# A change to a kernel

A Trainium2 kernel in raw Bass. Each change is traced through the code before it is run; then its result is given, and at the end why.

## The inputs

From the reference program:

~~~python
D_MODEL = 1024
BATCH = 1
SEQ = 512
DEPTH = 1
PLE_DIM = 256
D_FF = 2816
MLA_HEADS = 8
MLA_NOPE = 64
MLA_ROPE = 32
MLA_QK = MLA_NOPE + MLA_ROPE
MLA_V = 64
MLA_Q_RANK = 256
MLA_KV_RANK = 128
ROPE_THETA = 10000.0
DIFF_HEADS = 4
DIFF_QK = 64
DIFF_V = 2 * DIFF_QK
MIX_WIDTH = MLA_HEADS * MLA_V + DIFF_HEADS * DIFF_V
IN_SIZES = (MLA_Q_RANK, MLA_KV_RANK, MLA_ROPE,
            DIFF_HEADS * 2 * DIFF_QK, DIFF_HEADS * 2 * DIFF_QK, DIFF_HEADS * DIFF_V)
N_IN = sum(IN_SIZES)
IN_OFFSETS = [int(v) for v in np.cumsum(IN_SIZES)[:-1]]
Q_BLOCK = 128
EPS = 1e-6
CHUNK = 64
N_META = 16
HEAD_DIM = 64
ROPE_DIM = HEAD_DIM // 4
ROPE_THETA_2 = 500000.0
SB_HEADS = 8
DSA_HEADS = 8
KV_LATENT = 128
NOPE_DIM = HEAD_DIM - ROPE_DIM
IDX_HEADS = 8
IDX_DIM = 64
TOPK_MAX = 256
N_GROUPS = 4
EXP_PER_GROUP = 8
N_EXPERTS = N_GROUPS * EXP_PER_GROUP
TOP_E = 2
D_EXPERT = 512
EXPERT_BLOCK = 128
NORM_EPS = 1e-6
SB_W = SB_HEADS * HEAD_DIM
DSA_W = DSA_HEADS * HEAD_DIM
def setup_inputs(seed=0):
    out = dict(first_inputs(seed))
    for name, value in second_inputs(seed + 1).items():
        if name != "x":
            out[name + "_2"] = value
    return out
def setup_inputs(seed=0):
    import zlib
    import numpy as np
    out = dict(_drawn_inputs(seed))
    spreads = {}
    factors = {'g_ffn1': 2.9,
     'g_q_lat': 8.0,
     'g_kv_lat': 4.904,
     'g_mla_q': 8.0,
     'g_mla_k': 7.337,
     'g_diff_q': 3.609,
     'g_diff_k': 3.032,
     'g_diff_sub': 3.057,
     'g_ffn2': 3.96,
     'g_ple_in': 6.951,
     'b_ple_gate': 6.067,
     'g_ple_out': 3.373,
     'norm_mix_g_2': 3.454,
     'b_group_2': 48.168,
     'b_router_2': 41.064,
     'norm_final_g_2': 8.1,
     'norm_ffn_g_2': 8.0}
    for name, (base, spread) in spreads.items():
        noise = np.random.default_rng([zlib.crc32(name.encode()), seed]).standard_normal(out[name].shape)
        drawn = base * np.exp(spread * noise) if base else spread * noise
        out[name] = __import__('jax').numpy.asarray(drawn.astype(out[name].dtype))
    for name, factor in factors.items():
        out[name] = (out[name] * factor).astype(out[name].dtype)
    return out
~~~

## The kernel

This version passes the check below. Parts that the changes do not touch are left out, as marked.

~~~python
from contextlib import ExitStack
import numpy as np
import concourse.bass as bass
from concourse import mybir
from concourse.bass import ds
F32 = mybir.dt.float32
I32 = mybir.dt.int32
U32 = mybir.dt.uint32
ALU = mybir.AluOpType
ACT = mybir.ActivationFunctionType
AX = mybir.AxisListType.X
P = 128
D = 1024
PROJ2_STAGE = 8
KD = D // P
S1 = 512
META = 16
S2 = S1 + META
FF = 2816
FT = FF // P
TOK_TILES = [(0, 128), (128, 128), (256, 128), (384, 128), (512, 16)]
# ... lines 22 to 29 left out
EXPERTS, GROUPS, PER_GROUP, DE = 32, 4, 8, 512
ROWS = P // 2
BASE = EXPERTS // 2
SPILL = (2 * S2 - EXPERTS) // ROWS
PAIRS = BASE + SPILL
class Geometry:
    def __init__(self, tokens, cuts):
        self.T, self.cuts, self.n = tokens, cuts, tokens // cuts
    def psum(self, PS, bank, lo=0, hi=P):
# ... lines 39 to 41 left out
    def row(self, ap):
# ... lines 43 to 45 left out
    def matmul(self, nc, PS, bank, lhsT, rhs, start, stop, lo=0, m=P):
        for c in range(self.cuts):
            last = nc.tensor.matmul(PS[lo:lo + m, bank + c, 0:self.n], lhsT,
                                    rhs[:, c * self.n:(c + 1) * self.n], start=start, stop=stop)
        return last
# ... lines 51 to 55 left out
    def after(self, k=1):
# ... lines 57 to 74 left out
SHAPE_CONSTS = (("ident", P), ("tri", P), ("before", P), ("strict", P), ("negdiag", P), ("bd64", P), ("bd32", P),
# ... lines 76 to 95 left out
def constants():
# ... lines 97 to 137 left out
    rowid = [np.where(t < S2, t - (2 - j) * S2, 0).reshape(5, P).T for j in range(2)]
# ... lines 139 to 146 left out
    small = np.concatenate([c.pop("c_" + n) for n, _ in SHAPE_CONSTS], axis=1)
    c["shape_consts"] = small
    return c
def program(nc, I, out, dbg=None, stop=99):
    ctx = ExitStack()
    with ctx:
        HT0, XN0, WS0, CONST0 = 0, 4224, 8448, 14592
        WORK0, WORDS = 16512, 53200
        M = ctx.enter_context(nc.sbuf_tensor("M", [P, WORDS], F32))
        PS = ctx.enter_context(nc.psum_tensor("PS", [P, 8, 512], F32))
        def at(off, *shape, rows=(0, P), dt=None):
            size = int(np.prod(shape))
            assert off + size <= WORDS, (off, size)
            ap = M[rows[0]:rows[1], off:off + size]
            if dt is not None:
                ap = ap.bitcast(dt)
            if len(shape) == 2:
                return ap.rearrange("p (a b) -> p a b", b=shape[1])
            if len(shape) == 3:
                return ap.rearrange("p (a b c) -> p a b c", b=shape[1], c=shape[2])
            return ap
# ... lines 168 to 178 left out
        C = {n: const(w) for n, w in SHAPE_CONSTS}
# ... lines 180 to 182 left out
        ident = C["ident"]
# ... lines 184 to 188 left out
        stage_done = sem("stage_done")
        w_ready = [sem(f"w_ready{s}") for s in range(2)]
        w_used = [sem(f"w_used{s}") for s in range(2)]
        out_done = sem("out_done")
        WORKERS = 4
        stage_no = {}
        def stage(eng, name):
            n = stage_no[name] = stage_no.get(name, 0) + 1
            eng.drain().then_inc(stage_done, 1)
            eng.wait_ge(stage_done, WORKERS * n)
# ... lines 199 to 202 left out
        def bc(ap, n):
            return ap.unsqueeze(len(ap.shape)).to_broadcast(list(ap.shape) + [n])
        def over(ap, a):
            return ap.unsqueeze(1).to_broadcast([ap.shape[0], a, ap.shape[1]])
        def sems(*names):
            return [sem(n) for n in names]
# ... lines 209 to 216 left out
        def after(e, s, k=1):
# ... lines 218 to 225 left out
        def norm_front_act(act, src, squares, ready, lo=0):
# ... lines 227 to 229 left out
        def norm_front_pool(pool, squares):
            base = count("pool", sq_ready)
# ... lines 232 to 244 left out
        def norm_pe(pe, G, squares=None):
# ... lines 246 to 253 left out
        def norm_act(act, G, src, squares=None):
# ... lines 255 to 264 left out
        def norm_dve(dve, G, src, gain, dest=None, signal=True):
            dest = xnT if dest is None else dest
# ... lines 267 to 283 left out
        def residual_pe(pe, tiles, rhs, row_ready=None, ready_at=0):
            ring, base = rings["pe"], count("pe", acc_free)
# ... lines 286 to 298 left out
        def residual_dve(dve, scale):
            ring = rings["dve"]
            with dve.Fori(0, KD // 2) as i:
                for k in range(2):
                    s, ready, use = ring.looped(i, k)
                    dve.wait_ge(w_used[s], use + 1)
                    row = h1[:, ds(i * 2 + k, 1), :]
# ... lines 306 to 308 left out
        HALF = S1 // 2
# ... lines 310 to 327 left out
        MATS = 2 * FPAIRS + len(DOWN_CHUNKS)
# ... lines 329 to 338 left out
        def loads_of(rnd, m):
            whole, rest = divmod(MATS, 3)
# ... lines 341 to 413 left out
        def ffn_sp(sp, gate, up, down):
# ... lines 415 to 418 left out
            for m in range(MATS):
# ... lines 420 to 426 left out
                else:
                    j, q = DOWN_CHUNKS[m - 2 * FPAIRS]
                    lo, n = DOWN_PARTS[q]
                    rows = I[down].rearrange("(a p) n -> p a n", p=P)[:, 2 * lo:2 * (lo + n), 2 * P * j:2 * P * (j + 1)]
# ... lines 431 to 549 left out
        def weight_sums(dve, rnd, m):
# ... lines 551 to 556 left out
            A = lambda mt, k: raw_part(m, k, mt)
            nc.vector.tensor_tensor(wsum(m, "S1"), A(1, 0), A(1, 1), ALU.add).then_inc(weights_summed, 1)
            nc.vector.tensor_tensor(wsum(m, "S3"), A(0, 0), A(1, 0), ALU.subtract).then_inc(weights_summed, 1)
            dve.drain()
            nc.vector.tensor_tensor(wsum(m, "S2"), wsum(m, "S1"), A(0, 0), ALU.subtract).then_inc(weights_summed, 1)
            dve.drain()
            nc.vector.tensor_tensor(wsum(m, "S4"), A(0, 1), wsum(m, "S2"), ALU.subtract).then_inc(weights_summed, 1)
        def ffn_dve(dve, norm):
# ... lines 565 to 639 left out
            for t, (j, q) in enumerate(DOWN_CHUNKS):
# ... lines 641 to 648 left out
                row = [[h1[:, 2 * j + mt, HALF * n:HALF * n + HALF] for n in range(2)] for mt in range(2)]
# ... lines 650 to 699 left out
        SQ, RS = at(WORK0 + 19456, 4, S1), at(WORK0 + 21504, 4, S1)
# ... lines 701 to 765 left out
                            last = nc.tensor.matmul(PS[:, bank, :], WQ[:, a, job["lo"]:job["lo"] + P], qlat[:, a, :],
                                                    start=a == 0, stop=a == 1)
                    else:
                        last = nc.tensor.matmul(PS[:, bank, :], WKV[:, job["lo"]:job["lo"] + P], kvlat, start=True,
                                                stop=True)
# ... lines 771 to 825 left out
        def proj1_act(act):
# ... lines 827 to 850 left out
            def roots(r):
# ... lines 852 to 861 left out
                for k in range(2):
                    rs = RS[:, 2 * (r % 2) + k, :]
# ... lines 864 to 1059 left out
        def diff_heads_pe(pe):
            def scores(n):
# ... lines 1062 to 1064 left out
                for m in range(2):
                    rows = slice(64 * m, 64 * m + 64)
# ... lines 1067 to 1129 left out
        def diff_heads_dve(dve):
# ... lines 1131 to 1140 left out
            def combined(n):
                first, second = slice(2 * n, 2 * n + 1), slice(2 * n + 1, 2 * n + 2)
# ... lines 1143 to 1203 left out
        def mix1_act(act):
# ... lines 1205 to 1210 left out
            rows = after("act", acc_free, KD) - KD
# ... lines 1212 to 1229 left out
        def ple_act(act):
# ... lines 1231 to 1233 left out
            rows = after("act", acc_free, KD) - KD
# ... lines 1235 to 1249 left out
        def ple_dve(dve):
            ring = rings["dve"]
            norm_dve(dve, G1, h1, g["g_ple_in"])
            with dve.Fori(0, KD // 2) as i:
                for k in range(2):
                    dve.wait_ge(pgate_ready, i * 2 + (k + 1))
                    row = h1[:, ds(i * 2 + k, 1), :]
# ... lines 1257 to 1282 left out
        HN = at(WORK0 + 13472, 5, D)
# ... lines 1284 to 1331 left out
        tails_set, = sems("tails_set")
        def proj2_pool(pool):
# ... lines 1334 to 1336 left out
            nc.gpsimd.tensor_copy(CKM.rearrange("p (h m) -> p h m", h=8), over(CKV[:, 0:META], 8)).then_inc(tails_set, 1)
# ... lines 1338 to 1340 left out
        def proj2_pe(pe):
# ... lines 1342 to 1356 left out
            with pe.Fori(0, 4) as i:
# ... lines 1358 to 1364 left out
                for k in range(2):
                    pe.wait_ge(r_x, i * 2 + (k + 1))
                    G2.matmul(nc, PS, 4 + 2 * k, C["rot64"], R1[:, k, :], True, True).then_inc(r_rot, 1)
# ... lines 1368 to 1374 left out
            for k in range(2):
                pe.wait_ge(r_x, 8 + k + 1)
                G2.matmul(nc, PS, 4 + 2 * k, C["rot64"], R1[:, k, :], True, True).then_inc(r_rot, 1)
# ... lines 1378 to 1411 left out
            for pair in range(4):
                pe.wait_ge(b_free, pair + 1)
                G2.matmul(nc, PS, 4 + 2 * (pair % 2), WUK[:, pair * P:(pair + 1) * P], CKV, True, True).then_inc(b_ready, 1)
        def proj2_act(act):
# ... lines 1416 to 1424 left out
            with act.Fori(0, 4) as i:
                for k in range(2):
                    s, ready, use = ring.looped(i, k)
                    act.wait_ge(w_used[s], use + 1)
                    nc.scalar.activation(G2.row(R1[:, k, :]), G2.psum(PS, 2 * k), ACT.Copy).then_inc(r_x, 1)
# ... lines 1430 to 1434 left out
            nc.scalar.activation(G2.row(R1[64:P, 0, :]), G2.psum(PS, 0, 64, P), ACT.Copy).then_inc(r_x, 1)
            act.wait_ge(ck_ready, 2)
            nc.scalar.activation(G2.row(R1[:, 1, :]), G2.psum(PS, 2), ACT.Copy).then_inc(r_x, 1)
            act.wait_ge(ck_ready, 3)
            nc.scalar.activation(G2.row(CKV), G2.psum(PS, 0), ACT.Copy).then_inc(ck_out, 1)
# ... lines 1440 to 1443 left out
            for w, dest, n in jobs:
                k = after("act", v2_ready)
                act.wait_ge(v2_ready, k)
                if w < P and n == 256:
                    nc.scalar.activation(dest[:, 0:P], PS[0:w, 2 + (k - 1) % 2, 0:P], ACT.Copy)
                    nc.scalar.activation(dest[:, P:n], PS[32:32 + w, 2 + (k - 1) % 2, 0:P], ACT.Copy).then_inc(v2_free, 1)
                    continue
                nc.scalar.activation(dest, PS[0:w, 2 + (k - 1) % 2, 0:n], ACT.Copy).then_inc(v2_free, 1)
        def rope2_dve(dve, k, wait, dest):
# ... lines 1453 to 1459 left out
        def proj2_dve(dve):
# ... lines 1461 to 1471 left out
            for pair in range(4):
                dve.wait_ge(b_ready, pair + 1)
# ... lines 1474 to 1480 left out
        x_s, x_r, x_acc = sems("x_s", "x_r", "x_acc")
# ... lines 1482 to 1489 left out
        t_z, t_ln, t_sp, t_zc, t_a, t_av, t_ofree, t_sum = sems("t_z", "t_ln", "t_sp", "t_zc", "t_a", "t_av",
# ... lines 1491 to 1507 left out
        CHUNKS = [(j, pair, c) for j in range(5) for pair in range(4) for c in range(1 if KEYS[j] <= 512 else 2)]
# ... lines 1509 to 1529 left out
        def stick_pe(pe):
            def z(u):
                if u >= 2:
                    pe.wait_ge(t_a, u - 1)
                if u == 0:
                    for k in range(2):
                        rows = slice(64 * k, 64 * k + 64)
# ... lines 1537 to 1547 left out
                for k in range(2):
                    rows = slice(64 * k, 64 * k + 64)
# ... lines 1550 to 1601 left out
            def scores(c):
                j, pair, part = CHUNKS[c]
# ... lines 1604 to 1606 left out
                for k in range(2):
                    rows = slice(64 * k, 64 * k + 64)
# ... lines 1609 to 1621 left out
        def stick_act(act):
# ... lines 1623 to 1632 left out
            def weights(u):
                act.wait_ge(t_zc, u + 1)
                if u == 0:
                    nc.scalar.activation(AT4[0:META], zbanks(0), ACT.Exp).then_inc(t_a, 1)
# ... lines 1637 to 1640 left out
                nc.scalar.activation(AT[u % 3][:, 0:2 * n].rearrange("p (k n) -> p k n", k=2), zbanks(u),
                                     ACT.Exp).then_inc(t_a, 1)
            def positive(c):
                j, pair, part = CHUNKS[c]
# ... lines 1645 to 1665 left out
        def select_dve(dve):
            for j in range(5):
# ... lines 1668 to 1672 left out
                for h in range(8):
                    n = 4 * j + h // 2
                    yield select_step(j, 1 + h)
                    dve.wait_ge(x_r, sum(1 for cj, pair, _ in CHUNKS if 4 * cj + pair <= n))
# ... lines 1677 to 1715 left out
        e_s, e_x, e_p, e_pt, e_copied, e_av, e_os, e_pm = sems("e_s", "e_x", "e_p", "e_pt", "e_copied", "e_av",
# ... lines 1717 to 1747 left out
        def dsa_pe(pe):
            def scores_of_two(p):
                pair = (2 * p, 2 * p + 1)
# ... lines 1751 to 1754 left out
                if j < 4:
                    for part in range(1 if j < 3 else 2):
                        for n in pair:
                            h, bank = E_UNITS[n][1], main_bank(n)
                            rows = slice(64 * (h % 2), 64 * (h % 2) + 64)
# ... lines 1760 to 1770 left out
                for m in range(4):
                    for part in range(2):
                        for n in pair:
                            h, bank = E_UNITS[n][1], main_bank(n)
                            rows, to = slice(64 * h, 64 * h + 64), slice(32 * m, 32 * m + 32)
# ... lines 1776 to 1860 left out
        def dsa_pool(pool):
            for j in range(4):
# ... lines 1863 to 1865 left out
                nc.gpsimd.tensor_copy(PM[:, j % 2, :].rearrange("p (h m) -> p h m", h=8),
                                      PX[j % 2][:, :, 0:META]).then_inc(e_pm, 1)
# ... lines 1868 to 1872 left out
        def dsa_dve(dve):
# ... lines 1874 to 1879 left out
            def turned(what, dest, source):
                dve.wait_ge(e_pt, SLOT[what] + 1)
                nc.vector.tensor_copy(dest, source).then_inc(e_copied, 1)
            def out_rows(j):
# ... lines 1884 to 1888 left out
                nc.vector.tensor_tensor(OS[:, j % 2, 0:heads * 64].rearrange("p (h d) -> p h d", h=heads),
                                        PS[:, 6 + j % 2, 0:heads * 64].rearrange("p (h d) -> p h d", h=heads),
                                        bc(RSUM[:, n0:n0 + heads], 64), ALU.mult).then_inc(e_os, 1)
# ... lines 1892 to 1958 left out
        def gates_sp(sp):
# ... lines 1960 to 1962 left out
            sp.dma_start(slot(s, 0, KD, 2 * P), W2[:, :, OFF["ga"]:OFF["ga"] + 2 * P]).then_inc(w_ready[s], 16)
# ... lines 1964 to 1981 left out
        def early_gate_act(act):
            s, ready, use = rings["act"].chunk()
            for t in range(2):
# ... lines 1985 to 1990 left out
                nc.scalar.activation(G2.row(GA0[:, t, :]), G2.psum(PS, 2 * t), ACT.Copy).then_inc(t_ofree, 1)
# ... lines 1992 to 2068 left out
        def gates_dve(dve):
            ring = rings["dve"]
            places = [ring.chunk()] + [ring.chunk(1 if n == READY else 2) for n in range(len(UNITS))]
            def weight_sum(n, c, name):
                s = places[n + 1][0]
                A = lambda mt, k: graw(s, c, k, mt)
# ... lines 2075 to 2094 left out
            def tokens_summed_up(n, c, k):
# ... lines 2096 to 2098 left out
                nc.vector.tensor_tensor(token_sum(n, c, k), a, b, ALU.subtract).then_inc(tokens_summed, 1)
# ... lines 2100 to 2113 left out
            for n, (i, side) in enumerate(UNITS):
# ... lines 2115 to 2119 left out
                def added(dest, a, b):
                    nc.vector.tensor_tensor(dest, a, b, ALU.add).then_inc(block_taken, 1)
# ... lines 2122 to 2176 left out
        wo_in, hn_ready, hn_free = sems("wo_in", "hn_ready", "hn_free")
# ... lines 2178 to 2180 left out
        rw_in, ss_set, rs5, un_ready, u_stored = sems("rw_in", "ss_set", "rs5", "un_ready", "u_stored")
        ut_ready, ut_out, lg_ready = sems("ut_ready", "ut_out", "lg_ready")
        def out_pe(pe):
# ... lines 2184 to 2195 left out
            def rows(n, lo, half):
# ... lines 2197 to 2238 left out
        def out_act(act):
            nc.scalar.preload_act_table_set(LN)
            act.wait_ge(ss_set, 1)
            act.dma_start(u_dram[S2:S2 + 1, :], CMP[0:1, 0:D]).then_inc(u_stored, 16)
# ... lines 2243 to 2246 left out
            for n, (k, t, half) in enumerate(HN_JOBS):
# ... lines 2248 to 2265 left out
                nc.scalar.activation(C5["rs"][0:w, t:t + 1], C5["rs"][0:w, t:t + 1], ACT.Exp, scale=-0.5).then_inc(rs5, 1)
# ... lines 2267 to 2286 left out
                nc.vector.scalar_tensor_tensor(UN[0:w, t, :], HN[0:w, t, :], C5["rs"][0:w, t:t + 1], GROW[0:w],
                                               ALU.mult, ALU.mult).then_inc(un_ready, 1)
# ... lines 2289 to 2291 left out
        def mix2_sp(sp):
            proj2_sp(sp)
            gates_sp(sp)
            sp.wait_ge(stage_done, WORKERS * (PROJ2_STAGE + 2))
            sp.dma_start(WO, I["w_o_2"].rearrange("(a p) n -> p a n", p=P)).then_inc(wo_in, 16)
# ... lines 2297 to 2322 left out
        RG0 = WS0
        XT_, HH, HTT = at(RG0, D), at(RG0 + 2048, S1), at(RG0 + 3072, S1)
        SG2, GROW = at(RG0 + 4096, S1), at(RG0 + 5120, D)
        XG, YO = at(HT0, D), at(HT0 + 2048, D)
# ... lines 2327 to 2329 left out
        W2B = [at(WORK0 + 4096 * k, 4, D) for k in range(2)]
# ... lines 2331 to 2338 left out
        def small(*shape, dt=None):
            n = int(np.prod(shape))
            sc0[0] += n
            assert sc0[0] <= WORDS
            return at(sc0[0] - n, *shape, dt=dt)
        LG = small(5, 36)
        OHG, GE = small(5, 4), small(5, 4)
        EL, EL2, OH1, OH2 = small(5, 8), small(5, 8), small(5, 8), small(5, 8)
        T96, E12 = at(RG0 + 4096, 2, 5, 32), at(RG0 + 4416, 2, 5, 32)
        T48, ES, EARLIER = T96[:, 0], at(RG0 + 4736, 6, 32), at(RG0 + 5120, 10, 32)
# ... lines 2349 to 2368 stand in the diff
            "x_tp", "x_cp", "h_one", "h_done", "h_silu", "h_mul", "h_tp", "h_cp", "y_done", "y_cp")
        comb_in, frs, fout = [sem(f"comb_in{t}") for t in range(5)], sem("frs"), sem("fout")
        gfin_in, rows_stored, y_zeroed = sems("gfin_in", "rows_stored", "y_zeroed")
        hsum = sem("hsum")
        ZERO = at(WORK0 + 35328, D // 4)
        def zero_rows_pool(pool):
            nc.gpsimd.memset(ZERO, 0.0)
            pool.drain()
            pool.dma_start(y_dram.rearrange("(c r) (k d) -> (r k) c d", r=32, k=4),
                           ZERO.unsqueeze(1).to_broadcast([P, 2 * S2 // 32, D // 4])).then_inc(y_zeroed, 16)
            pool.wait_ge(y_zeroed, 16)
        def route_sp(sp):
            sp.wait_ge(stage_done, WORKERS * (PROJ2_STAGE + 3))
            sp.dma_start(GROW, I["norm_ffn_g_2"].to_broadcast([P, D])).then_inc(rw_in, 16)
# ... lines 2383 to 2406 stand in the diff
                return ins
            tt, ts_, stt = nc.vector.tensor_tensor, nc.vector.tensor_scalar, nc.vector.scalar_tensor_tensor
            dve.wait_ge(lg_ready, 5)
            for t, (lo, w) in enumerate(TOK_TILES):
                tt(LG[0:w, t, :], PS[0:w, 6, 36 * t:36 * t + 36], g["router_bias"][0:w], ALU.add)
            nc.vector.memset(ES[:, 5, :], 0.0)
            dve.drain()
            G, EG = LG[:, :, 0:4], LG[:, :, 4:36].rearrange("p t (g e) -> p t g e", g=4)
# ... lines 2415 to 2424 left out
            first_best(EL, C5["m1"], C["g8"], 8, OH1)
            then(stt(EL2, OH1, -BIG, EL, ALU.mult, ALU.add))
            first_best(EL2, C5["m2"], C["g8"], 8, OH2)
            then(tt(OHG, OHG, bc(C["valid"], 4), ALU.mult))
            for j, oh in enumerate((OH1, OH2)):
                tt(E12[:, j].rearrange("p t (g e) -> p t g e", g=4), OHG.unsqueeze(3).to_broadcast([P, 5, 4, 8]),
# ... lines 2431 to 2437 stand in the diff
                return nc.vector.reduce_sum(by_choice(C10[name]), T96, axis=AX)
            def by_choice(column):
                return column.rearrange("p (j t) -> p j t", j=2)
            flat96 = T96.rearrange("p j t e -> p (j t) e")
            then(per_expert("pair", C["pair0"]))
            then(per_expert("half", C["half0"]))
            ts_(C10["step"], C10["pair"], -1.0, float(BASE - 1), ALU.mult, ALU.add)
            then(stt(C10["eid"], C10["half"], float(BASE) / ROWS, C10["pair"], ALU.mult, ALU.add))
            tt(EARLIER, over(C["iota"][:, 0:32], 10), bc(C10["eid"], 32), ALU.is_lt)
# ... lines 2447 to 2453 stand in the diff
            nc.vector.reduce_sum(by_choice(C10["rank"]), T96, axis=AX)
            then(nc.vector.reduce_sum(NOV, n256, axis=AX))
            tt(q80, bc(C10["rank"], 8), over(STEP64, 10), ALU.is_ge)
            then(tt(flat96, EARLIER, over(NOV, 10), ALU.mult))
            nc.vector.reduce_sum(C10["q"], q80, axis=AX)
            then(nc.vector.reduce_sum(by_choice(C10["ob"]), T96, axis=AX))
# ... lines 2460 to 2463 left out
            then(tt(C10["ob"], C10["ob"], C10["step"], ALU.add))
            tt(C10["in"], C10["in"], C10["half"], ALU.add)
            then(stt(C10["ob"], C10["q"], 0.0, C10["ob"], ALU.is_gt, ALU.mult))
            then(tt(C10["pair"], C10["pair"], C10["ob"], ALU.add))
            for j in range(2):
                B = BH[:, j, :].rearrange("p (t s) -> p t s", t=5)
# ... lines 2470 to 2484 stand in the diff
            then(nc.vector.reciprocal(C5["den"], C5["den"]))
            then(tt(C5["ga1"], C5["gsum"], C5["den"], ALU.mult))
            tt(C5["ga2"], C5["ga1"], C5["ex"], ALU.mult)
            then(nc.vector.tensor_copy(BE[0], NOV))
            cur = 0
            for s in (1, 2, 4, 8, 16):
# ... lines 2491 to 2494 left out
            cmp3 = CMP[:, 384:384 + 32 * SPILL].rearrange("p (b e) -> p b e", e=32)
            ts_(PAIRS_F[:, 0:1], ends[:, 31:32], float(BASE), None, ALU.add)
            ts_(PAIRS_F[:, 1:2], ends[:, 31:32], 1.0, None, ALU.add)
            then(tt(cmp3, over(ends, SPILL), bc(C["iota"][:, 0:SPILL], 32), ALU.is_le))
            nc.vector.tensor_copy(PAIRS_I, PAIRS_F)
            for k in range(2):
# ... lines 2501 to 2507 stand in the diff
        def experts_sp(sp):
            def up_weights(experts):
                for part in range(2):
                    tiles = slice(part * KD // 2, (part + 1) * KD // 2)
# ... lines 2512 to 2517 stand in the diff
            def others(i, experts):
# ... lines 2519 to 2526 stand in the diff
                others(i, (i, i + BASE))
            gate_weights(0, (0, BASE))
# ... lines 2529 to 2536 stand in the diff
                pair(i * 2 + 1, 0)
# ... lines 2538 to 2544 stand in the diff
                sp.wait_ge(h_one, i + (BASE - 1))
                gate_weights(0, experts)
                others(i + (BASE - 1), experts)
        def expert(name, e, tiles):
            w = I[name][e:e + 1] if isinstance(e, int) else I[name][ds(e, 1)]
            return w.rearrange("o (p a) n -> p (o a) n", p=P)
# ... lines 2551 to 2558 left out
        def scatter_rows(pool, b):
            nc.gpsimd.tensor_copy(IDY, YT[:, ds(b, 1)])
            pool.drain()
            nc.gpsimd.indirect_dma_start(
                out=y_dram, out_offset=bass.IndirectOffsetOnAxis(ap=IDY.bitcast(U32), axis=0), in_=YO, in_offset=None,
                bounds_check=2 * S2 - 1, oob_is_err=False).then_inc(y_st, 16)
        def first_rows_pool(pool):
            pool.wait_ge(u_stored, 96)
            pool.wait_ge(rows_named, 1)
            gather_rows(pool, 0)
        def experts_pool(pool):
            pairs = pairs_of(pool)
            pool.wait_ge(x_tp, 2)
            gather_rows(pool, 1)
            with pool.Fori(2, pairs) as i:
                pool.wait_ge(x_tp, i + 1)
# ... lines 2575 to 2585 stand in the diff
                for a in range(KD):
                    last = nc.tensor.transpose(PS[:, a // 4, (a % 4) * P:(a % 4) * P + P],
                                               XG.rearrange("t (p c) -> t c p", c=KD)[:, a, :], ident)
                last.then_inc(x_tp, 1)
            def both(bank, wide, weights, a, start, stop):
                for k in range(2):
# ... lines 2592 to 2606 left out
                last.then_inc(h_done, 1)
            def w2(i):
                pe.wait_ge(h_mul, i + 2)
                for a in range(4):
                    last = nc.tensor.transpose(PS[:, 4, a * P:(a + 1) * P],
                                               HH.rearrange("t (p c) -> t c p", c=4)[:, a, :], ident)
# ... lines 2613 to 2621 stand in the diff
            transpose_rows(16)
            with pe.Fori(0, AHEAD // 2) as i:
                for c in range(2):
                    w1_w3(i * 2 + c, c, i * 32 + 32)
                    transpose_rows(i * 32 + (16 * c + 32))
                    w2(i * 2 + c)
            rest = pe.value_load(PAIRS_I[0:1, 1:2], min_val=1, max_val=SPILL + 1)
            with pe.Fori(0, rest) as i:
                w1_w3(i + AHEAD, 0, i * 32 + (16 * AHEAD + 32))
# ... lines 2631 to 2638 stand in the diff
            def rows_out():
                nc.scalar.activation(YO.rearrange("p (c n) -> p c n", c=2), PS[:, 5:7, :], ACT.Copy).then_inc(y_cp, 1)
            act.wait_ge(h_one, 1)
            nc.scalar.activation(SG2, PS[:, 2, :], ACT.Silu).then_inc(h_silu, 1)
            act.wait_ge(y_done, 1)
            rows_out()
            with act.Fori(1, pairs) as i:
                act.wait_ge(h_one, i + 1)
                nc.scalar.activation(SG2, PS[:, 2, :], ACT.Silu).then_inc(h_silu, 1)
                act.wait_ge(y_done, i + 1)
                act.wait_ge(y_st, i * 16)
                rows_out()
        def experts_dve(dve):
            def rows_in(n):
                dve.wait_ge(x_tp, n + 1)
                nc.vector.tensor_copy(XT_.rearrange("p (c n) -> p c n", c=2), PS[:, 0:2, :]).then_inc(x_cp, 1)
            def hidden(i):
                dve.wait_ge(h_silu, i + 1)
                dve.wait_ge(h_done, i + 1)
                nc.vector.tensor_tensor(HH, SG2, PS[:, 3, :], ALU.mult).then_inc(h_mul, 1)
            def turned(i):
                dve.wait_ge(h_tp, i + 1)
                nc.vector.tensor_copy(HTT, PS[:, 4, :]).then_inc(h_cp, 1)
            rows_in(1)
            with dve.Fori(0, pairs_of(dve) - 1) as i:
                hidden(i)
# ... lines 2665 to 2690 stand in the diff
            nc.scalar.preload_act_table_set(LN_EXP)
            for t, (lo, w) in enumerate(TOK_TILES):
                act.wait_ge(hsum, t + 1)
                nc.scalar.activation(JUNK[0:w], HN[0:w, t, :], ACT.Square, accum_out=C5["ss"][0:w, t:t + 1])
                act.drain()
                nc.scalar.activation(C5["rs"][0:w, t:t + 1], C5["ss"][0:w, t:t + 1], ACT.Ln, bias=eps_col[0:w],
                                     scale=1.0 / D)
# ... lines 2698 to 2733 stand in the diff
        CONSTS_IN = 48
        @block.gpsimd
        def _(pool):
            stage(pool, "pool")
            after("pool", sq_ready, KD)
            if stop > 1:
# ... lines 2740 to 2785 left out
        def _(sp):
# ... lines 2787 to 2789 left out
            sp.dma_start(at(CONST0, SHAPE_COLS), I["shape_consts"]).then_inc(consts_in, 16)
            sp.dma_start(hT[:, :, 0:META], I["meta_columns"]).then_inc(consts_in, 16)
            sp.dma_start(at(GAIN0, GAIN_COLS), I["gain_columns"]).then_inc(consts_in, 16)
# ... lines 2793 to 2798 left out
            if dbg is not None:
                sp.wait_ge(stage_done, WORKERS * stage_no["pool"])
                dbg(sp, out_done, dict(M=M))
            else:
                sp.wait_ge(out_done, 16 * OUT_DMAS)
VIEWS = ("p",)
def kernel(**inputs):
# ... lines 2806 to 2809 left out
    I = {n: nc.dram_tensor(n, a.shape, F32, kind="ExternalInput").ap() for n, a in arrays.items()}
# ... lines 2811 to 2827 left out
~~~

## The check

Each version is built for the chip and then run in the instruction-level simulator with its race detector on. The run must end, and the outputs must be finite and agree with the reference within bounds. A version can fail by a data race, a semaphore race, a deadlock, NaN or inf, wrong values, a read of memory that it has not written, or a refusal by the build. The simulator fills memory that was never written with NaN and refuses most reads of bytes that still belong to an earlier tile. The race detector takes semaphore waits and drains, with what follows from them, as order. Queue order serves between TensorE's matmuls and transposes, except in the row-tile case below; on another engine it does not order a compute instruction's write after an earlier compute instruction's read, whatever the distance. It also counts as data races, when nothing orders them, two engines on one PSUM bank and 32-partition quadrant, reads included; two matmuls from different row tiles of one tiling mode into one bank and quadrant; and two Pool instructions in which different Q7 cores both read or both write the same 16 partitions, the cores being counted from each operand's start partition. A wait on an engine's compute instruction covers its earlier compute instructions. Most reads of SBUF or PSUM bytes last written under another tensor's name are refused, padding included.

## Change 1, to the kernel above

~~~diff
--- before.py
+++ after.py
@@ -2349,20 +2349,25 @@
         NOV = small(32)
         BE = [small(32), small(32)]
         C5 = {n: small(5) for n in ("gmax", "gsum", "mx", "m1", "m2", "ex", "den", "ga1", "ga2", "ss", "rs")}
-        C10 = {n: small(10) for n in ("rank", "pair", "half", "ob", "q", "in", "eid", "step")}
+        C10 = {n: small(10) for n in ("rank", "pair", "half", "ob", "q", "in", "eid", "step", "last")}
+        LAST_PAIR = small(1)
         STEP64 = small(8)
         BT, YT, SECOND = small(PAIRS, dt=I32), small(PAIRS, dt=I32), small(PAIRS)
         EBF, EBI, PAIRS_F, PAIRS_I = small(2, SPILL + 1), small(2, SPILL + 1, dt=I32), small(2), small(2, dt=I32)
         IDX, IDY = small(1, dt=I32), small(1, dt=I32)
-        CG = [at(WORK0 + 18592 + 1024 * n, D) for n in range(10)]
-        GFIN = at(XN0, D)
+        CG = [at(base + 2 * D * n, 2, D) for base in (XN0, WORK0 + 8192) for n in range(2)]
+        CG4 = [at(HT0 + 3072, D), at(WORK0 + 12288, D)]
+        GFIN = GROW
+        LAST_SLOTS = [at(HT0 + 1024 + P * n, P) for n in range(8)] + [at(RG0 + 1024 + 640 + P * n, P) for n in range(2)]
+        LAST_GATES = at(RG0 + 1024, S2)
         u_dram = nc.dram_tensor("u_rows", (S2 + 1, D), F32, kind="Internal").ap()
         y_dram = nc.dram_tensor("expert_rows", (2 * S2, D), F32, kind="Internal").ap()
-        ge_in, ge_out, ex_in, ex_out = sems("ge_in", "ge_out", "ex_in", "ex_out")
-        e_onehot, e_counted, slots_ready, buf_ready, rows_named = sems("e_onehot", "e_counted", "slots_ready", "buf_ready",
-                                                                       "rows_named")
+        choice_in, choice_out = sems("choice_in", "choice_out")
+        routing_given, routing_made, rows_named = sems("routing_given", "routing_made", "rows_named")
+        last_gates, last_added = sems("last_gates", "last_added")
         w1_in = [sem(f"w1_in{c}") for c in range(2)]
-        w3_in0, w3_in1, w2_in = sems("w3_in0", "w3_in1", "w2_in")
+        w3_in0, w3_in1, w2_in0, w2_in1 = sems("w3_in0", "w3_in1", "w2_in0", "w2_in1")
+        w2_in = (w2_in0, w2_in1)
         w3_in = (w3_in0, w3_in1)
         g_in, y_st = sems("g_in", "y_st")
         x_tp, x_cp, h_one, h_done, h_silu, h_mul, h_tp, h_cp, y_done, y_cp = sems(
@@ -2383,24 +2388,24 @@
             sp.dma_start(RW[:, :, 0:4], wcols("w_group_2", 0, 4)).then_inc(rw_in, 16)
             sp.dma_start(RW[:, :, 4:36], wcols("w_router_2", 0, 32)).then_inc(rw_in, 16)
         def route_act(act):
-            act.wait_ge(ge_in, 1)
-            nc.scalar.activation(GE, GE, ACT.Exp).then_inc(ge_out, 1)
-            act.wait_ge(ex_in, 1)
-            nc.scalar.activation(C5["ex"], C5["ex"], ACT.Exp).then_inc(ex_out, 1)
+            act.wait_ge(choice_in, 1)
+            nc.scalar.activation(GE, GE, ACT.Exp).then_inc(choice_out, 1)
+            act.wait_ge(choice_in, 2)
+            nc.scalar.activation(C5["ex"], C5["ex"], ACT.Exp).then_inc(choice_out, 1)
         def route_pe(pe):
-            pe.wait_ge(e_onehot, 1)
+            pe.wait_ge(routing_given, 1)
             columns = ES.rearrange("p t e -> p (t e)")
             nc.tensor.matmul(PS[:, 0, 0:192], C["before"], columns, start=True, stop=False)
             for k in range(1, 6):
                 last = nc.tensor.matmul(PS[:, 0, 32 * k:192], ones, columns[:, 0:192 - 32 * k], start=False, stop=k == 5)
-            last.then_inc(e_counted, 1)
+            last.then_inc(routing_made, 1)
             for j in range(2):
-                pe.wait_ge(slots_ready, j + 1)
+                pe.wait_ge(routing_given, j + 2)
                 for t in range(5):
                     last = nc.tensor.matmul(PS[:, 2, 0:PAIRS], BH[:, j, t * P:(t + 1) * P],
                                             AH[:, j, t * PAIRS:(t + 1) * PAIRS],
                                             start=j == t == 0, stop=j == 1 and t == 4)
-            last.then_inc(buf_ready, 1)
+            last.then_inc(routing_made, 1)
         def route_dve(dve):
             def then(ins):
                 dve.drain()
@@ -2431,7 +2436,7 @@
                    oh.unsqueeze(2).to_broadcast([P, 5, 4, 8]), ALU.mult)
             ts_(STEP64, C["iota"][:, 1:9], float(ROWS), None, ALU.mult)
             dve.drain()
-            tt(ES[:, 0:5, :], E12[:, 0], E12[:, 1], ALU.add).then_inc(e_onehot, 1)
+            tt(ES[:, 0:5, :], E12[:, 0], E12[:, 1], ALU.add).then_inc(routing_given, 1)
             def per_expert(name, values):
                 then(tt(T96, E12, values.unsqueeze(1).to_broadcast([P, 2, 5, 32]) if len(values.shape) == 3 else
                         values.unsqueeze(1).unsqueeze(1).to_broadcast([P, 2, 5, 32]), ALU.mult))
@@ -2447,7 +2452,7 @@
             q80 = CMP[:, 0:80].rearrange("p (a m) -> p a m", m=8)
             n256 = CMP[:, 128:384].rearrange("p (a m) -> p a m", m=8)
             dve.wait_ge(u_stored, 96)
-            dve.wait_ge(e_counted, 1)
+            dve.wait_ge(routing_made, 1)
             tt(T96, E12, PS[:, 0, 0:160].rearrange("p (t e) -> p t e", t=5).unsqueeze(1).to_broadcast([P, 2, 5, 32]),
                ALU.mult)
             then(tt(n256, bc(PS[:, 0, 160:192], 8), over(STEP64, 32), ALU.is_gt))
@@ -2470,15 +2475,15 @@
                 A = AH[:, j, :].rearrange("p (t b) -> p t b", t=5)
                 tt(A, over(C["iota"][:, 0:PAIRS], 5), bc(C10["pair"][:, 5 * j:5 * j + 5], PAIRS), ALU.is_equal)
                 then(tt(B, over(C["iota"], 5), bc(C10["in"][:, 5 * j:5 * j + 5], P), ALU.is_equal))
-                tt(A, A, bc(C["rowid"][:, 5 * j:5 * j + 5], PAIRS), ALU.mult).then_inc(slots_ready, 1)
-            tt(GE, G, bc(C5["gmax"], 4), ALU.subtract).then_inc(ge_in, 1)
-            tt(C5["ex"], C5["m2"], C5["m1"], ALU.subtract).then_inc(ex_in, 1)
-            dve.wait_ge(ge_out, 1)
+                tt(A, A, bc(C["rowid"][:, 5 * j:5 * j + 5], PAIRS), ALU.mult).then_inc(routing_given, 1)
+            tt(GE, G, bc(C5["gmax"], 4), ALU.subtract).then_inc(choice_in, 1)
+            tt(C5["ex"], C5["m2"], C5["m1"], ALU.subtract).then_inc(choice_in, 1)
+            dve.wait_ge(choice_out, 1)
             then(nc.vector.reduce_sum(C5["gsum"], GE, axis=AX))
             nc.vector.reciprocal(C5["gsum"], C5["gsum"])
-            dve.wait_ge(ex_out, 1)
+            dve.wait_ge(choice_out, 2)
             then(ts_(C5["den"], C5["ex"], 1.0, None, ALU.add))
-            dve.wait_ge(buf_ready, 1)
+            dve.wait_ge(routing_made, 2)
             then(ts_(SECOND, PS[:, 2, 0:PAIRS], -float(S2), -float(S2), ALU.is_ge, ALU.mult))
             stt(BT, PS[:, 2, 0:PAIRS], 2.0 * S2, SECOND, ALU.add, ALU.add).then_inc(rows_named, 1)
             ts_(YT, PS[:, 2, 0:PAIRS], 2.0 * S2, None, ALU.add)
@@ -2501,7 +2506,12 @@
                 nc.vector.memset(EBF[:, k, 0:1], float(BASE - 1 + BASE * k))
             then(nc.vector.reduce_sum(EBF[:, 0, 1:SPILL + 1], cmp3, axis=AX))
             then(nc.vector.tensor_copy(EBF[:, 1, 1:SPILL + 1], EBF[:, 0, 1:SPILL + 1]))
+            ts_(LAST_PAIR, PAIRS_F[:, 0:1], -1.0, None, ALU.add)
             then(ts_(EBI, EBF, float(EXPERTS - 1), None, ALU.min))
+            for j in range(2):
+                stt(C10["last"][:, 5 * j:5 * j + 5], C10["pair"][:, 5 * j:5 * j + 5], LAST_PAIR, C5[f"ga{j + 1}"],
+                    ALU.is_equal, ALU.mult)
+            dve.drain()
         def pairs_of(eng):
             return eng.value_load(PAIRS_I[0:1, 0:1], min_val=BASE, max_val=PAIRS)
         AHEAD = BASE - 2
@@ -2512,6 +2522,11 @@
                     for k in range(2):
                         sp.dma_start(W3B[k][:, tiles, :], expert("w3_2", experts[k], KD)[:, tiles, :]
                                      ).then_inc(w3_in[part], 16)
+            def down_weights(experts):
+                for part in range(2):
+                    for k in range(2):
+                        sp.dma_start(W2B[k][:, 2 * part:2 * part + 2, :],
+                                     expert("w2_2", experts[k], 4)[:, 2 * part:2 * part + 2, :]).then_inc(w2_in[part], 16)
             def gate_weights(c, experts):
                 for k in range(2):
                     sp.dma_start(W1B[c][k], expert("w1_2", experts[k], KD)).then_inc(w1_in[c], 16)
@@ -2519,8 +2534,7 @@
                 sp.wait_ge(h_done, i)
                 up_weights(experts)
                 sp.wait_ge(y_done, i)
-                for k in range(2):
-                    sp.dma_start(W2B[k], expert("w2_2", experts[k], 4)).then_inc(w2_in, 16)
+                down_weights(experts)
             def pair(i, c):
                 sp.wait_ge(h_one, i)
                 gate_weights(c, (i + 1, i + (BASE + 1)))
@@ -2529,8 +2543,8 @@
             sp.wait_ge(stage_done, WORKERS * (PROJ2_STAGE + 4))
             sp.wait_ge(u_stored, 96)
             up_weights((0, BASE))
-            for k in range(2):
-                sp.dma_start(W2B[k], expert("w2_2", BASE * k, 4)).then_inc(w2_in, 16)
+            down_weights((0, BASE))
+            sp.dma_start(GFIN, I["norm_final_g_2"].rearrange("(o n) -> o n", o=1).to_broadcast([P, D])).then_inc(gfin_in, 16)
             sp.wait_ge(g_in, 16)
             gate_weights(1, (1, BASE + 1))
             with sp.Fori(0, AHEAD // 2 - 1) as i:
@@ -2538,7 +2552,6 @@
                 pair(i * 2 + 2, 1)
             pair(AHEAD - 1, 0)
             others(AHEAD, (AHEAD, AHEAD + BASE))
-            sp.wait_ge(stage_done, WORKERS * (PROJ2_STAGE + 5))
             last = sp.value_load(PAIRS_I[0:1, 1:2], min_val=1, max_val=SPILL + 1)
             with sp.Fori(0, last) as i:
                 experts = [sp.value_load(EBI[0:1, k, ds(i, 1)], min_val=0, max_val=EXPERTS - 1) for k in range(2)]
@@ -2575,11 +2588,11 @@
                 gather_rows(pool, i)
                 pool.wait_ge(y_cp, i)
                 scatter_rows(pool, i - 2)
-            for last in (2, 1):
-                pool.wait_ge(y_cp, pairs - last + 2)
-                scatter_rows(pool, pairs - last)
-            pool.wait_ge(y_st, pairs * 16)
+            pool.wait_ge(y_cp, pairs)
+            scatter_rows(pool, pairs - 2)
+            pool.wait_ge(y_st, pairs * 16 - 16)
             pool.sem_inc(rows_stored, 1)
+        LAST_BANKS = (0, 2, 5, 0, 2)
         def experts_pe(pe):
             def transpose_rows(gathered):
                 pe.wait_ge(g_in, gathered)
@@ -2613,9 +2626,10 @@
                 last.then_inc(h_tp, 1)
                 pe.wait_ge(h_cp, i + 1)
                 pe.wait_ge(y_cp, i + 1)
-                pe.wait_ge(w2_in, i * 32 + 32)
-                for half in range(2):
-                    for a in range(4):
+                for a in range(4):
+                    if a % 2 == 0:
+                        pe.wait_ge(w2_in[a // 2], i * 32 + 32)
+                    for half in range(2):
                         last = both(5 + half, HTT, lambda k: W2B[k][:, a, 512 * half:512 * half + 512], a,
                                     a == 0, a == 3)
                 last.then_inc(y_done, 1)
@@ -2631,8 +2645,23 @@
                 transpose_rows(i * 16 + (16 * AHEAD + 32))
                 w2(i + AHEAD)
             pe_last = pairs_of(pe) - 1
+            pe.wait_ge(routing_given, 4)
+            for t, (lo, w) in enumerate(TOK_TILES):
+                dest = PS[:, 7, lo:lo + w] if w == P else PS[:, 4, 0:w]
+                for j in range(2):
+                    last = nc.tensor.matmul(dest, LAST_SLOTS[2 * t + j][0:w], ident[0:w, 0:w], start=j == 0, stop=j == 1)
+            last.then_inc(routing_made, 1)
             w1_w3(pe_last, 0, rest * 32 + (16 * AHEAD + 32))
+            pe.wait_ge(last_gates, 1)
             w2(pe_last)
+            pe.wait_ge(y_cp, pe_last + 2)
+            for t, (lo, w) in enumerate(TOK_TILES):
+                if t > 2:
+                    pe.wait_ge(hsum, t - 2)
+                for half in range(2):
+                    last = nc.tensor.matmul(PS[0:w, LAST_BANKS[t] + half, :], LAST_GATES[:, lo:lo + w],
+                                            YO[:, 512 * half:512 * half + 512], start=True, stop=True)
+                last.then_inc(last_added, 1)
         def experts_act(act):
             nc.scalar.preload_act_table_set(SILU)
             pairs = pairs_of(act)
@@ -2665,26 +2694,47 @@
                 rows_in(i + 2)
                 turned(i)
             dve_last = pairs_of(dve) - 1
+            for t, (lo, w) in enumerate(TOK_TILES):
+                for j in range(2):
+                    n = 5 * j + t
+                    ins = nc.vector.tensor_scalar(LAST_SLOTS[2 * t + j][0:w], C["iota"][0:w], C10["in"][0:w, n:n + 1],
+                                                  C10["last"][0:w, n:n + 1], ALU.is_equal, ALU.mult)
+            ins.then_inc(routing_given, 1)
+            dve.wait_ge(routing_made, 3)
+            nc.vector.tensor_copy(LAST_GATES[:, 0:S1], PS[:, 7, :])
+            nc.vector.tensor_copy(LAST_GATES[:, S1:S2], PS[:, 4, 0:META]).then_inc(last_gates, 1)
             hidden(dve_last)
             turned(dve_last)
         def final_dve(dve):
-            dve.wait_ge(gfin_in, 16)
+            def rows_of(t, j):
+                return CG4[j] if t == 4 else CG[t][:, j, :]
             def normed(t):
                 w = TOK_TILES[t][1]
+                if t == 0:
+                    dve.wait_ge(gfin_in, 16)
                 dve.wait_ge(frs, t + 1)
-                nc.vector.scalar_tensor_tensor(CG[2 * t][0:w], HN[0:w, t, :], C5["rs"][0:w, t:t + 1], GFIN[0:w],
+                nc.vector.scalar_tensor_tensor(rows_of(t, 0)[0:w], HN[0:w, t, :], C5["rs"][0:w, t:t + 1], GFIN[0:w],
                                                ALU.mult, ALU.mult).then_inc(fout, 1)
-            for t, (lo, w) in enumerate(TOK_TILES):
-                dve.wait_ge(comb_in[t], 32)
+            def weighted(t):
+                w = TOK_TILES[t][1]
+                dve.wait_ge(comb_in[t], COMB_IN[t])
                 for j in range(2):
-                    ins = nc.vector.scalar_tensor_tensor(HN[0:w, t, :], CG[2 * t + j][0:w],
-                                                         C5[f"ga{j + 1}"][0:w, t:t + 1], HN[0:w, t, :], ALU.mult, ALU.add)
-                    if j:
-                        ins.then_inc(hsum, 1)
-                    else:
-                        dve.drain()
-                if t > 1:
-                    normed(t - 2)
+                    nc.vector.scalar_tensor_tensor(HN[0:w, t, :], rows_of(t, j)[0:w], C5[f"ga{j + 1}"][0:w, t:t + 1],
+                                                   HN[0:w, t, :], ALU.mult, ALU.add)
+                    dve.drain()
+            def last_pair(t):
+                w = TOK_TILES[t][1]
+                dve.wait_ge(last_added, t + 1)
+                row = HN[0:w, t, :].rearrange("p (c n) -> p c n", c=2)
+                nc.vector.tensor_tensor(row, row, PS[0:w, LAST_BANKS[t]:LAST_BANKS[t] + 2, :], ALU.add).then_inc(hsum, 1)
+            weighted(0)
+            weighted(1)
+            last_pair(0)
+            for t in range(2, 5):
+                weighted(t)
+                last_pair(t - 1)
+                normed(t - 2)
+            last_pair(4)
             normed(3)
             normed(4)
         def final_act(act):
@@ -2698,36 +2748,38 @@
                 act.drain()
                 nc.scalar.activation(C5["rs"][0:w, t:t + 1], C5["rs"][0:w, t:t + 1], ACT.Exp, scale=-0.5).then_inc(frs, 1)
         OUT_DMAS = 5
+        COMB_IN = (16, 16, 16, 16, 32)
         def moe_sp(sp):
             route_sp(sp)
             experts_sp(sp)
-            sp.wait_ge(stage_done, WORKERS * (PROJ2_STAGE + 6))
             sp.wait_ge(rows_stored, 1)
-            for t, (lo, w) in enumerate(TOK_TILES):
-                for j in range(2):
-                    sp.dma_start(CG[2 * t + j][0:w], y_dram[j * S2 + lo:j * S2 + lo + w, :]).then_inc(comb_in[t], 16)
-            sp.dma_start(GFIN, I["norm_final_g_2"].rearrange("(o n) -> o n", o=1).to_broadcast([P, D])).then_inc(gfin_in, 16)
+            by_choice = y_dram.rearrange("(j t) d -> t j d", j=2)
+            for t, (lo, w) in enumerate(TOK_TILES[0:4]):
+                sp.dma_start(CG[t], by_choice[lo:lo + w]).then_inc(comb_in[t], 16)
+            for j in range(2):
+                sp.dma_start(CG4[j][0:META], by_choice[S1:S2, j, :]).then_inc(comb_in[4], 16)
             for t, (lo, w) in enumerate(TOK_TILES):
                 sp.wait_ge(fout, t + 1)
                 first = META if t == 0 else 0
                 if out is not None:
-                    sp.dma_start(out[0, lo + first - META:lo + w - META, :], CG[2 * t][first:w]).then_inc(out_done, 16)
+                    rows = CG4[0] if t == 4 else CG[t][:, 0, :]
+                    sp.dma_start(out[0, lo + first - META:lo + w - META, :], rows[first:w]).then_inc(out_done, 16)
         def moe_pool(pool):
             first_rows_pool(pool); stage(pool, "pool")
-            experts_pool(pool); stage(pool, "pool")
+            experts_pool(pool)
             if dbg is not None: stage(pool, "pool")
         def moe_pe(pe):
             route_pe(pe); stage(pe, "pe")
-            experts_pe(pe); stage(pe, "pe")
+            experts_pe(pe)
             if dbg is not None: stage(pe, "pe")
         def moe_act(act):
             route_act(act); stage(act, "act")
-            experts_act(act); stage(act, "act")
+            experts_act(act)
             final_act(act)
             if dbg is not None: stage(act, "act")
         def moe_dve(dve):
             route_dve(dve); stage(dve, "dve")
-            experts_dve(dve); stage(dve, "dve")
+            experts_dve(dve)
             final_dve(dve)
             if dbg is not None: stage(dve, "dve")
         block = ctx.enter_context(nc.Block())
~~~

### Trace

1. Hunks in order.
   - Declarations: C10 gains "last"; LAST_PAIR is new; CG moves to XN0 and WORK0+8192; CG4 is new; GFIN becomes GROW; LAST_SLOTS and LAST_GATES go into gaps of HT0 and RG0; semaphores merge into choice_in/out and routing_given/made; w2_in splits in two.
   - route_act, route_pe and route_dve use the merged semaphores.
   - route_dve tail: LAST_PAIR and C10["last"].
   - experts_sp: down_weights in halves, the GFIN load moved early, the `PROJ2_STAGE + 5` wait removed.
   - experts_pool: the last scatter is dropped.
   - experts_pe: banks 7 and 4 for gates, loop order in w2, gate matmuls into banks 0, 2, 5, 0, 2.
   - experts_dve: slots and gates. final_dve: last_pair.
   - moe_*: the experts stage is removed and the result loads are reshaped.

2. Merged semaphores. routing_given is incremented by DVE only: 1 after ES, 2 and 3 after the two A products, 4 after LAST_SLOTS. PE waits 1, 2, 3, 4. routing_made is incremented by PE only: 1, 2, 3, and DVE waits the same values. choice_in goes 1, 2 on DVE and choice_out 1, 2 on ACT. One engine raises each, in its own order, so no wait has two possible sources.

3. Down weights. Each part gets two DMAs of 16 per pair, so pair i needs 32i+32 on w2_in[0] and again on w2_in[1]; PE waits exactly that at a=0 and a=2. The next load follows `sp.wait_ge(y_done, i)`. With `a` outermost, the two output halves' groups are open together but in separate banks, 5 and 6, so no start flag of one half clears a group of the other. Counts close.

4. Dropped scatter. For pairs=16, the loop i=2..15 scatters 0..13, then `scatter_rows(pool, pairs - 2)` does 14: 15 scatters, y_st 240 = 16*16-16. w2(0) waits y_cp 1 before the first rows_out, so y_cp carries one credit and rows_out(14) makes 16, the value waited for. PE then waits y_cp pe_last+2 = 17, which is rows_out(15). ACT waits y_st 240 before overwriting YO. Pair 15's rows stay at the zeros of zero_rows_pool and are added through LAST_GATES. Closed.

5. New matmul operands. LAST_SLOTS take HT0+1024..2048 and RG0+1664..1920; LAST_GATES takes RG0+1024..1552. XG ends at HT0+1024, YO starts at HT0+2048, XT_ ends at RG0+1024, HH starts at RG0+2048. No overlap among the printed expert buffers. Bank 7 receives four 128-column groups at disjoint columns, each opened and closed before the next, so clearing the bits over the bank harms none. Bank 4 is next written by w2(pe_last), behind last_gates.

6. Result loads. CG writes XN0..+4096 and WORK0+8192..12288 after rows_stored, which follows rows_out(pairs-2) but not w1_w3(pe_last). Does that last pass read these words? The placement of W1B and W3B is left out. If these are W1B[1], its last reader is pair 13, since pairs from 14 use c=0. The printed lines do not decide it, so nothing rests on it.

7. Which stage is `PROJ2_STAGE + 4`? The old experts_sp waits +4, loads weights, waits `g_in, 16`, and later waits +5 before reading PAIRS_I. The old moe_sp waits +6 before reading y_dram. The moe workers had exactly two stages, after route and after experts. A +5 wait inside experts_sp cannot be the experts stage, because the loads that finish the experts come after it. So +5 ends route, +6 ended experts, and +4 ends the out phase. SP past +4 therefore runs beside route_dve.

8. Removed +5 wait. SP's value_load of PAIRS_I follows others(AHEAD, ...), which waits h_done 14 and y_done 14. PE raises those only after its own route stage, which needs the DVE drain. PAIRS_I and EBI stay ordered.

9. GFIN. `GFIN = GROW` and `SG2, GROW = at(RG0 + 4096, S1), at(RG0 + 5120, D)`, so GFIN covers RG0+5120..6144. Its DMA is issued after `sp.wait_ge(stage_done, WORKERS * (PROJ2_STAGE + 4))`, `sp.wait_ge(u_stored, 96)` and the weight DMA issues. Out-phase reads of GROW are behind +4, so those are safe.
   Does route use the same words? `EARLIER = ... at(RG0 + 5120, 10, 32)` covers RG0+5120..5440, on 128 partitions, wholly inside GFIN.

10. DVE side. `tt(EARLIER, over(C["iota"][:, 0:32], 10), bc(C10["eid"], 32), ALU.is_lt)` runs in route_dve after the +4 stage. It waits lg_ready and route-local work, then DVE waits `u_stored, 96` and `routing_made, 1`, then reads in `tt(flat96, EARLIER, over(NOV, 10), ALU.mult)`. Is the DMA held until that read? The only data-dependent SP waits before it are stage +4 and u_stored 96, and u_stored counts stores of u rows, which do not depend on EARLIER. `sp.wait_ge(g_in, 16)`, which through rows_named would come after the read, stands after the GFIN DMA. Conversely, DVE has no wait on gfin_in until normed(0) in final_dve. Neither the write nor the read of EARLIER is ordered with the DMA.

11. Correction to a possible defence: the weight DMAs queued ahead on SP give no order either. The Trainium skill's DMA page says issue order does not give completion order and that the completion semaphore is the ordering available; no such wait lies between here. If the gain row lands between write and read, the overflow base sums also become wrong, but the unordered pair exists on every schedule.

12. Weighing. Semaphore counts, the dropped scatter, the PSUM groups and PAIRS_I close. The CG placement stays undecided. The certain fault is the GFIN DMA into EARLIER's words during routing. The race detector should report it in the routing phase, before any final value is compared. Forecast: data race.

Verdict before the run: it fails with a data race (chance of passing: 4 in 100).

### Result

The version failed with a data race.

~~~text
RaceCondition: Single-core race (core 0)
WRITE(M) without proper synchronization with prior op WRITE(M) that updates gfin_in to 16, but this WRITE only waited on gfin_in >= 0. The prior op is SDMA packets on HWDGE queue of SP (qSPDynamicHW) engines 0,1,2,3,4,5,6,7,8,9,10,11,12,13,14,15 (#166 on engine 0).
Prior Instruction I-12139 :  SP DMACopy out=[dt.float32@M_set+13568:[[53200, 128], [1, 1024]]] in=[dt.float32@norm_final_g_2_set:[[0, 128], [1, 1024]]] queue=qSPDynamicHW mode=Copy oob_is_err=True cce_op=AluOpType.bypass single_packet=False ant_dge_precooked=True  update:S[gfin_in]+=16
Current Instruction I-11618 : DVE TensorTensor out=[dt.float32@M_set+13568:[[53200, 128], [1, 320]]] in=[dt.float32@M_set+15744:[[53200, 128], [0, 10], [1, 32]], dt.float32@M_set+52079:[[53200, 128], [1, 10], [0, 32]]] op=AluOpType.is_lt 
~~~

## Why change 1 failed

Another version passed the same check. Against the failing version:

~~~diff
--- before.py
+++ after.py
@@ -2544,8 +2544,8 @@
             sp.wait_ge(u_stored, 96)
             up_weights((0, BASE))
             down_weights((0, BASE))
+            sp.wait_ge(g_in, 16)
             sp.dma_start(GFIN, I["norm_final_g_2"].rearrange("(o n) -> o n", o=1).to_broadcast([P, D])).then_inc(gfin_in, 16)
-            sp.wait_ge(g_in, 16)
             gate_weights(1, (1, BASE + 1))
             with sp.Fori(0, AHEAD // 2 - 1) as i:
                 pair(i * 2 + 1, 0)
@@ -2588,9 +2588,10 @@
                 gather_rows(pool, i)
                 pool.wait_ge(y_cp, i)
                 scatter_rows(pool, i - 2)
-            pool.wait_ge(y_cp, pairs)
-            scatter_rows(pool, pairs - 2)
-            pool.wait_ge(y_st, pairs * 16 - 16)
+            rest = pool.value_load(PAIRS_I[0:1, 1:2], min_val=1, max_val=SPILL + 1)
+            pool.wait_ge(y_cp, rest + (BASE - 1))
+            scatter_rows(pool, rest + (BASE - 3))
+            pool.wait_ge(y_st, rest * 16 + 16 * (BASE - 2))
             pool.sem_inc(rows_stored, 1)
         LAST_BANKS = (0, 2, 5, 0, 2)
         def experts_pe(pe):
~~~

`GFIN = GROW` puts the final gain at RG0+5120 = 8448+5120 = 13568, the offset in both instructions. EARLIER, `at(RG0 + 5120, 10, 32)`, is its first 320 words.

SP issues the GFIN load after `PROJ2_STAGE + 4`, `u_stored, 96` and the first weight DMAs. None of these waits depends on route_dve. DVE writes EARLIER in I-11618 without having waited on gfin_in, which is first waited on in `normed(0)`, so DMA I-12139 and this write are unordered. The message names that pair. The later read of EARLIER in `tt(flat96, ...)` is equally unordered.

Before the change, `GFIN = at(XN0, D)` was loaded after `PROJ2_STAGE + 6` and rows_stored.

The repair moves `sp.wait_ge(g_in, 16)` ahead of the load. The first gather waits rows_named, which DVE raises on BT after it has written and read EARLIER. That is real ordering, so it cures the fault.

The rule is in the message. The Trainium skill's DMA page agrees that completion semaphores are the ordering available. A chip is exposed too: gain data can replace EARLIER before its read and spoil the slot bases, or EARLIER can overwrite gains. The damage depends on timing and was not run.

The trace in hindsight. Steps 9 and 10 decided it: GFIN at RG0+5120..6144 contains EARLIER at RG0+5120..5440, and the `g_in` wait stands after the DMA. The message names the write of EARLIER, one of the two accesses that step 10 calls unordered. Step 6 stayed open on left-out buffer lines (W1B, W3B); step 4 inferred the extra y_cp credit from printed waits. The passing version keeps the CG placement and the dropped last scatter, so the simulator accepts both there; this settles nothing about the chip.

To carry over. When a load is moved earlier and its destination is renamed onto a shared region, list every view at that offset and check that a wait before the DMA follows their last use, rather than standing just after it.
